# A change to a kernel

A Trainium2 kernel in raw Bass. Each change is traced through the code before it is run; then its result is given, and at the end why.

## The inputs

From the reference program:

~~~python
D_MODEL = 1024
BATCH = 1
SEQ = 512
DEPTH = 1
D_MIX = D_MODEL
ATTN_WIDTH = D_MIX // 2
HEAD_DIM = 64
N_HEADS = ATTN_WIDTH // HEAD_DIM
CONV_WIDTH = D_MIX - ATTN_WIDTH
CONV_GROUPS = CONV_WIDTH // HEAD_DIM
CONV_K = 31
D_IN = 3 * ATTN_WIDTH + N_HEADS + 2 * CONV_WIDTH
D_FF = int(math.ceil((8 * D_MODEL / 3) / 256) * 256)
Q_BLOCK = 128
N_MOD = 6
EPS = 1e-6
DEPTH_2 = 2
N_A_LAYERS = DEPTH_2 // 2
N_B_LAYERS = DEPTH_2 - N_A_LAYERS
M_EXPAND = 2
M_D_INNER = M_EXPAND * D_MODEL
M_HEADDIM = 64
M_HEADS = M_D_INNER // M_HEADDIM
M_GROUPS = 4
M_D_STATE = 128
M_D_CONV = 4
M_CHUNK = 128
M_CONV_DIM = M_D_INNER + 2 * M_GROUPS * M_D_STATE
M_IN_DIM = 2 * M_D_INNER + 2 * M_GROUPS * M_D_STATE + M_HEADS
SB_HEAD_DIM = 64
SB_HEADS = D_MODEL // SB_HEAD_DIM
SB_WIDTH = SB_HEADS * SB_HEAD_DIM
SB_BLOCK = 128
_drawn_inputs = setup_inputs
def setup_inputs(seed=0):
    out = dict(first_inputs(seed))
    for name, value in second_inputs(seed + 1).items():
        if name != "x":
            out[name + "_2"] = value
    return out
def setup_inputs(seed=0):
    import zlib
    import numpy as np
    out = dict(_drawn_inputs(seed))
    spreads = {}
    factors = {'conv_b': 8.0,
     'conv_ln_g': 3.706,
     'conv_ln_b': 8.0,
     'mix_pre_g': 2.847,
     'mix_post_g': 3.576,
     'ffn_pre_g': 2.721,
     'ffn_post_g': 4.053,
     'ada_b': 3.491,
     'ada_b_2': 4.789,
     'norm_g_2': 2.669,
     'm_conv_b_2': 8.0,
     'm_d_2': 11.914,
     'm_norm_g_2': 4.145,
     'kv_ada_b_2': 8.0,
     'kv_norm_g_2': 8.0}
    for name, (base, spread) in spreads.items():
        noise = np.random.default_rng([zlib.crc32(name.encode()), seed]).standard_normal(out[name].shape)
        drawn = base * np.exp(spread * noise) if base else spread * noise
        out[name] = __import__('jax').numpy.asarray(drawn.astype(out[name].dtype))
    for name, factor in factors.items():
        out[name] = (out[name] * factor).astype(out[name].dtype)
    return out
~~~

## The kernel

This version passes the check below. Parts that the changes do not touch are left out, as marked.

~~~python
from contextlib import ExitStack
import numpy as np
import concourse.bass as bass
from concourse import mybir
F32 = mybir.dt.float32
F32R = mybir.dt.float32r
ALU = mybir.AluOpType
ACT = mybir.ActivationFunctionType
AX = mybir.AxisListType
P = 128
S = 512
TB = S // P
D = 1024
KT = D // P
EPS = 1e-6
NEG = -1.0e30
AW = D // 2
HD = 64
H1 = AW // HD
CT = AW // P
CK = 31
DFF = 2816
FT = DFF // P
MI = 2 * D
MT = MI // P
MH = MI // HD
MG = 4
MN = 128
XT = (MI + 2 * MG * MN) // P
# ... lines 30 to 34 left out
FIRST = {}
NPAN = 0
for _name, _n in SEGS:
    FIRST[_name] = NPAN
    NPAN += _n
COUNT = dict(SEGS)
# ... lines 41 to 45 left out
ADA_FIRST = 10
# ... lines 47 to 54 left out
CST = dict(ident=0, upper=1, neg_after=2, neg_from=3, ones=4)
def at(c, i):
    return c + 2 * i
def pairs(e, n, body):
    if n // 2 >= 2:
        with e.Fori(0, n // 2) as i:
            for u in range(2):
                body(i, u)
    else:
        for i in range(n // 2):
            for u in range(2):
                body(i, u)
    if n % 2:
        body(n // 2, 0)
def build(nc, x_in, panels, ada, vecs, cst, w_f, w_dt, x_kept, ac_rows, out):
    ctx = ExitStack()
    with ctx:
        def sem(name):
            return ctx.enter_context(nc.semaphore(name))
        def sbuf(scope, name, shape, dt=F32):
            return scope.enter_context(nc.sbuf_tensor(name, shape, dt))
        x = sbuf(ctx, "x", [P, KT, S])
        hhi = sbuf(ctx, "hhi", [P, KT, S], F32R)
        hlo = sbuf(ctx, "hlo", [P, KT, S], F32R)
# ... lines 79 to 87 left out
        coef = sbuf(ctx, "coef", [P, 3, KT])
        eps = sbuf(ctx, "eps", [P, 1])
        ps = ctx.enter_context(nc.psum_tensor("ps", [P, 8, S], F32))
        MODB = 4
        ident = consts[:, CST["ident"], :]
        ones = consts[:, CST["ones"], :]
        def v(name, i=None, n=None):
            a, w = VEC[name]
            if i is None:
                return vec[:, a:a + w]
            return vec[:, a + i:a + i + (n or 1)]
        def m(name, n=KT):
            return mod[:, MOD[name]:MOD[name] + n]
        w_landed = [sem("w_landed0"), sem("w_landed1")]
        hi_split = sem("hi_split")
        lo_split = sem("lo_split")
        panels_used = sem("panels_used")
        pair_free = [sem("pair_free0"), sem("pair_free1")]
# ... lines 106 to 116 left out
        def load_panel(e, c, i):
            if c + (0 if isinstance(i, int) else 0) >= 2 or not isinstance(i, int):
                e.wait_ge(lo_split, at(c - 1, i))
            e.dma_start(raw[:, c % 2, :, :].rearrange("p t n -> p (t n)"),
                        panels[at(c, i)]).then_inc(w_landed[c % 2], 16)
# ... lines 122 to 126 left out
        def split_hi(e, c, i):
            e.wait_ge(w_landed[c % 2], (c // 2 + i + 1) * 16)
            if c >= 2 or not isinstance(i, int):
                e.wait_ge(panels_used, at(c - 1, i))
            e.activation(whi[:, c % 2, :, :], raw[:, c % 2, :, :], ACT.Copy).then_inc(hi_split, 1)
        def split_lo(e, c, i):
            e.wait_ge(hi_split, at(c + 1, i))
            e.tensor_tensor(wlo[:, c % 2, :, :], raw[:, c % 2, :, :], whi[:, c % 2, :, :].bitcast(F32),
                            ALU.subtract).then_inc(lo_split, 1)
# ... lines 136 to 146 left out
        def ada_columns(e, c, i):
            e.wait_ge(acc_ready, at(c + 1, i))
            for b in range(2):
                col = c * 2 + i * 4 + b
                mm = e.matmul(ps[:, MODB, col:col + 1] if isinstance(i, int) else ps[:, MODB, bass.ds(col, 1)],
                              ada_acc[:, c % 2, b * P:(b + 1) * P], ones[:, 0:1], start=True, stop=True)
            mm.then_inc(mod_done, 1)
# ... lines 154 to 157 left out
        PASSES = ((whi, 0), (whi, 1), (wlo, 0))
        def in_panel(e, c, qc, i, src, by_token):
            e.wait_ge(lo_split, at(c + 1, i))
            e.wait_ge(pair_free[qc % 2], qc // 2 + 1 + i)
            for b in range(TB if by_token else 2):
                for k in range(KT):
                    for n, (w, part) in enumerate(PASSES):
                        flags = dict(start=(k == 0 and n == 0), stop=(k == KT - 1 and n == 2))
                        if by_token:
                            o = ps[:, 2 * (qc % 2) + b // 2, (b % 2) * 256:(b % 2) * 256 + 256]
                            mm = e.matmul(o, src[part][:, k, b * P:(b + 1) * P],
                                          w[:, c % 2, 2 * k:2 * k + 2, :], **flags)
                        else:
                            mm = e.matmul(ps[:, 2 * (qc % 2) + b, :], w[:, c % 2, 2 * k + b, :],
                                          src[part][:, k, :], **flags)
            mm.then_inc(panels_used, 1)
        def out_projection(e, name, parts, ready=None):
            c0, n = FIRST[name], COUNT[name]
            per = n // len(parts)
            def panel(c, i, src, k0, first, last):
                e.wait_ge(lo_split, at(c + 1, i))
                for k2 in range(2):
                    for b in range(8):
                        for j, (w, part) in enumerate(PASSES):
                            rhs = (src[part][:, k0 + k2, :] if isinstance(i, int) else
                                   src[part][:, bass.ds(k0 + k2 + i * 4, 1), :])
                            mm = e.matmul(ps[:, b, :], w[:, c % 2, k2 * 8 + b, :], rhs,
# ... lines 185 to 187 left out
            for s, src in enumerate(parts):
                lo = 1 if s == 0 else 0
                hi = per - 1 if s == len(parts) - 1 else per
                base = c0 + s * per
# ... lines 192 to 196 left out
                if mid >= 4:
                    with e.Fori(0, mid // 2) as i:
                        for u in range(2):
                            panel(base + lo + u, i, src, 2 * (lo + u), False, False)
                    rest = range(lo + mid // 2 * 2, hi)
                else:
                    rest = range(lo, hi)
                for k in rest:
# ... lines 205 to 211 stand in the diff
                    load_panel(e, c0 + u + 4, i)
                if hi:
                    split_hi(e, c0 + u + 2, i)
                if lo:
                    split_lo(e, c0 + u + 2, i)
# ... lines 217 to 223 stand in the diff
        def out_block(name, parts):
# ... lines 225 to 299 stand in the diff
                            read_mod(dve, *mods)
# ... lines 301 to 357 stand in the diff
                                if k:
                                    lo(k - 1)
                            lo(KT - 1)
# ... lines 361 to 390 stand in the diff
                dve.memset(w[:].bitcast(F32), 0.0).then_inc(ws_ready, 1)
            dve.wait_ge(ws_ready, base + 2)
            dve.tensor_copy(whi_s[:, :, 0:n], raw_s[:, :, 0:n]).then_inc(ws_ready, 1)
            dve.wait_ge(ws_ready, base + 3)
            dve.tensor_tensor(wlo_s[:, :, 0:n], raw_s[:, :, 0:n], whi_s[:, :, 0:n].bitcast(F32),
                              ALU.subtract).then_inc(ws_ready, 1)
        def small_projection(pe, whi_s, wlo_s, ready):
            pe.wait_ge(ws_ready, ready)
            for k in range(KT):
                for n, (w, part) in enumerate(((whi_s, hhi), (whi_s, hlo), (wlo_s, hhi))):
                    mm = pe.matmul(ps[:, 5, :], w[:, k, :], part[:, k, :], start=(k == 0 and n == 0),
                                   stop=(k == KT - 1 and n == 2))
            mm.then_inc(small_done, 1)
# ... lines 404 to 432 left out
        with nc.Block() as block:
            @block.sync
            def _(sp):
                sp.dma_start(vec[:], vecs).then_inc(setup, 16)
                sp.dma_start(consts[:].rearrange("p a b -> p (a b)"), cst).then_inc(setup, 16)
                for c in range(2):
                    load_ada(sp, c, 0)
                sp.dma_start(x[:], x_in).then_inc(small_landed, 16)
                for c in range(2):
                    load_panel(sp, c, 0)
                for c in range(2, ADA_FIRST + 2):
                    load_ada(sp, c, 0)
                for c in range(2, 4):
                    load_panel(sp, c, 0)
            @block.scalar
# ... lines 448 to 453 stand in the diff
            def _(dve):
                dve.memset(eps[:], EPS).then_inc(pair_free[0], 1)
                dve.memset(coef[:], 0.0).then_inc(pair_free[1], 1)
                dve.wait_ge(ada_chain, 1)
                n = 1
                for c in range(ADA_FIRST):
# ... lines 460 to 476 left out
                split_lo(dve, 0, 0)
                split_lo(dve, 1, 0)
                dve.wait_ge(small_landed, 16)
            @block.tensor
            def _(pe):
# ... lines 482 to 488 stand in the diff
            u = sbuf(seg, "u", [P, CT, CK - 1 + S])
            cv = sbuf(seg, "cv", [P, CT, S])
            ncum = sbuf(seg, "ncum", [H1, S])
            sg = sbuf(seg, "sg", [P, 2, S])
            conv_step = sem("conv_step")
            lf_ready = sem("lf_ready")
            pad_ready = sem("pad_ready")
            def conv_taps(dve, n0, n1):
                for n in range(n0, n1):
                    j, tap = n % CT, n // CT
                    w = v("conv_w", j * CK + tap)
                    src = u[:, j, tap:tap + S]
# ... lines 501 to 508 left out
            with ExitStack() as tmp:
# ... lines 510 to 514 left out
                c0, q0, a0 = 0, 0, ADA_FIRST
                segs = [("conv", 4), ("q1", 2), ("k1", 2), ("v1", 2)]
                with nc.Block() as block:
                    @block.sync
                    def _(sp):
                        sp.dma_start(wf_raw[:].rearrange("p k n -> p (k n)"), w_f).then_inc(small_landed, 16)
                        def step(i, r):
                            load_panel(sp, c0 + r + 4, i)
                            load_ada(sp, a0 + r + 2, i)
                        pairs(sp, 10, step)
                    @block.gpsimd
                    def _(pool):
                        pairs(pool, 10, lambda i, r: ada_multiply(pool, a0 + r, i))
                    @block.scalar
                    def _(act):
                        at0 = 0
                        for name, n in segs:
                            def step(i, r, name=name, at0=at0):
# ... lines 533 to 543 left out
                                else:
                                    t = 2 * r + (CT if name == "k1" else 0)
                                    act.activation(qk[:, t:t + 2, :], bank, ACT.Copy,
                                                   scale=HD ** -0.5 if name == "q1" else 1.0
# ... lines 548 to 554 left out
                    def _(dve):
# ... lines 556 to 572 left out
                        dve.tensor_tensor(ft[:, 3, :], ft[:, 2, :], ft[:, 1, :], ALU.add).then_inc(lf_ready, 1)
                        dve.wait_ge(lf_ready, 2)
                        dve.tensor_tensor_scan(ncum[:], one_row[:], ft[:, 3, :], 0.0, ALU.mult,
                                               ALU.add).then_inc(lf_ready, 1)
                        dve.wait_ge(pair_free[0], 3)
                        dve.wait_ge(pair_free[1], 3)
                        for k in range(4, 10):
                            ada_sum(dve, a0 + k, 0)
                            split_lo(dve, k + 2, 0)
                            conv_taps(dve, (k - 4) * TAPS_EARLY // 6, (k - 3) * TAPS_EARLY // 6)
                    @block.tensor
                    def _(pe):
# ... lines 585 to 591 stand in the diff
                        for r in range(2):
                            in_panel(pe, 8 + r, 8 + r, 0, (hhi, hlo), True)
                            ada_columns(pe, a0 + 8 + r, 0)
            NU = TB * H1
            with ExitStack() as tmp:
# ... lines 597 to 606 left out
                A = {k: sem("a1_" + k) for k in ("s_done", "max", "nmax", "exp", "t_done", "pt_ready", "pv_done",
# ... lines 608 to 610 left out
                with nc.Block() as block:
# ... lines 612 to 698 left out
                    def _(dve):
# ... lines 700 to 746 left out
                        for j in range(CT):
                            dve.scalar_tensor_tensor(out=cv[:, j, :], in0=ps[:, 4, :], scalar=-1.0 / AW,
                                                     in1=cv[:, j, :], op0=ALU.mult,
                                                     op1=ALU.add).then_inc(A["centred"], 1)
                        dve.wait_ge(A["std"], 1)
                        dve.reciprocal(lrs[:], lstd[:]).then_inc(A["rstd"], 1)
                        dve.wait_ge(A["rstd"], 1)
                        for j in range(CT):
                            dve.scalar_tensor_tensor(out=cv[:, j, :], in0=cv[:, j, :], scalar=v("ln_g", j),
                                                     in1=lrs[:], op0=ALU.mult,
                                                     op1=ALU.mult).then_inc(A["scaled"], 1)
                        for j in range(CT):
                            dve.wait_ge(A["silu"], j + 1)
                            dve.tensor_copy(hhi[:, CT + j, :], lsq[:, j, :]).then_inc(A["chi"], 1)
                            dve.wait_ge(A["chi"], j + 1)
# ... lines 762 to 768 stand in the diff
            fg = sbuf(seg, "fg", [P, 2, S])
            g_ready = sem("g_ready")
            prod_ready = sem("prod_ready")
            fhi_ready = sem("fhi_ready")
            flo_ready = sem("flo_ready")
            c0, q0, a0 = FIRST["ffn_in"], 10, 20
            parts = [(0, ADA_C2 - a0), (ADA_C2 - a0, FT)]
            with nc.Block() as block:
                @block.sync
                def _(sp):
                    pairs(sp, FT, lambda i, r: (load_panel(sp, c0 + r + 4, i), load_ada(sp, a0 + r + 2, i)))
                @block.gpsimd
                def _(pool):
                    for lo, hi in parts:
                        pairs(pool, hi - lo, lambda i, r, lo=lo: ada_multiply(pool, a0 + lo + r, i))
                @block.scalar
                def _(act):
                    def step(i, r):
                        pair = (q0 + r) % 2
                        act.wait_ge(panels_used, at(c0 + r + 1, i))
                        act.activation(fg[:, pair, :], ps[:, 2 * pair, :], ACT.Silu).then_inc(g_ready, 1)
                        split_hi(act, c0 + r + 2, i)
                    pairs(act, FT, step)
                @block.vector
                def _(dve):
                    def step(i, r):
# ... lines 795 to 803 left out
                        dve.tensor_tensor(flo[:, bass.ds(t, 1), :], fg[:, pair, :],
                                          fhi[:, bass.ds(t, 1), :].bitcast(F32),
                                          ALU.subtract).then_inc(pair_free[pair], 1)
                        split_lo(dve, c0 + r + 2, i)
                    pairs(dve, FT, step)
# ... lines 809 to 818 stand in the diff
            acT = sbuf(seg, "acT", [MH, S])
            state = sbuf(seg, "state", [P, MG, MI // MG])
            dt_seq = sem("dt_seq")
            x_stored = sem("x_stored")
            x_back = sem("x_back")
            G = {k: sem("g_" + k) for k in ("z", "gated", "sq", "ss", "std", "rs", "scaled", "hi", "lo")}
            c0, q0, a0 = FIRST["xbc"], 32, 42
            with ExitStack() as tmp:
# ... lines 827 to 835 left out
                with nc.Block() as block:
                    @block.sync
                    def _(sp):
                        sp.dma_start(wd_raw[:].rearrange("p k n -> p (k n)"), w_dt).then_inc(small_landed, 16)
                        sp.dma_start(x_kept, x[:]).then_inc(x_stored, 16)
                        pairs(sp, XT // 2 - 2, lambda i, r: (load_panel(sp, c0 + r + 4, i),
                                                             load_ada(sp, a0 + r + 2, i)))
                        for r in range(2):
                            load_panel(sp, c0 + r + 4, XT // 4 - 1)
                    @block.gpsimd
                    def _(pool):
                        pairs(pool, XT // 2, lambda i, r: ada_multiply(pool, a0 + r, i))
                    @block.scalar
                    def _(act):
                        act.activation(aneg[:, 0:1], v("a_log")[0:MH, :], ACT.Exp).then_inc(dt_seq, 1)
                        def step(i, r):
# ... lines 852 to 868 left out
                    def _(dve):
# ... lines 870 to 872 left out
                        def step(i, r):
# ... lines 874 to 896 left out
                        dve.tensor_tensor(dtT[:], dtt[:, 2, :], dtt[:, 1, :], ALU.add).then_inc(dt_seq, 1)
# ... lines 898 to 901 left out
                        for c in range(TB):
                            w = slice(c * P, (c + 1) * P)
                            dve.tensor_tensor_scan(acT[:, w], one_row[:, w], dtt[:, 3, w], 0.0, ALU.mult,
                                                   ALU.add).then_inc(dt_seq, 1)
# ... lines 906 to 913 stand in the diff
            NN = TB * NB
            c0, q0 = FIRST["z"], 44
            QUARTERS = [range(2 * n, 2 * n + 2) if n < NB else range(n + NB, n + NB + 1) if n < 3 * NB else range(0)
# ... lines 917 to 923 left out
            def norm_part(dve, g):
                dve.wait_ge(G["std"], g + 1)
                dve.reciprocal(state[:, g, :], state[:, g, :]).then_inc(G["rs"], 1)
# ... lines 927 to 942 left out
            with ExitStack() as tmp:
# ... lines 944 to 960 left out
                with nc.Block() as block:
# ... lines 962 to 1115 left out
                    def _(pool):
                        for n in range(NN):
                            c, b = n // NB, n % NB
                            pool.wait_ge(M["dec"], n + 1)
                            pool.wait_ge(M["cbm"], c + 1)
                            pool.tensor_tensor(dec[:, n % 2, :, :], dec[:, n % 2, :, :],
                                               cb[:, b // 2, :].unsqueeze(1).to_broadcast([P, HB, P]),
                                               ALU.mult).then_inc(M["mat"], 1)
                    @block.vector
                    def _(dve):
# ... lines 1126 to 1147 left out
                        for c in range(TB):
# ... lines 1149 to 1197 left out
                            if c < TB - 1:
                                for g in range(MG):
# ... lines 1200 to 1203 left out
                                    else:
# ... lines 1205 to 1209 left out
                                        dve.tensor_tensor(state[:, g, :], state[:, g, :], ps[:, 4 + g % 2, :],
                                                          ALU.add).then_inc(M["state"], 1)
            y2 = (sbuf(seg, "y2hi", [P, KT, S], F32R), sbuf(seg, "y2lo", [P, KT, S], F32R))
            c0 = FIRST["m_out"]
            with nc.Block() as block:
# ... lines 1215 to 1227 stand in the diff
                    norm_part(dve, 3)
# ... lines 1229 to 1235 stand in the diff
                def _(pe):
                    out_projection(pe, "m_out", [(hhi, hlo), y2], ready=(G["lo"], MT))
        with ExitStack() as seg:
            k2 = sbuf(seg, "k2", [P, KT, S])
            v2 = sbuf(seg, "v2", [P, TB, D])
            q2 = sbuf(seg, "q2", [P, KT, S])
            z2 = sbuf(seg, "z2", [P, KT, S])
            with ExitStack() as tmp:
# ... lines 1244 to 1250 stand in the diff
                with nc.Block() as block:
                    @block.sync
                    def _(sp):
                        for r in range(2):
                            load_ada(sp, NADA - 2 + r, 0)
                        stream(sp, "k2", load=True)
                        stream(sp, "v2", load=True)
                        stream(sp, "q2", load=True)
                        stream(sp, "z2", load=True)
                    @block.gpsimd
                    def _(pool):
                        for r in range(2):
                            ada_multiply(pool, NADA - 2 + r, 0)
                    @block.scalar
                    def _(act):
                        for s, (name, by_token, _) in enumerate(segs):
                            def step(i, r, s=s, name=name):
                                pair = (q0 + r) % 2
                                act.wait_ge(panels_used, at(c0 + 4 * s + r + 1, i))
                                bank = ps[:, 2 * pair:2 * pair + 2, :]
# ... lines 1271 to 1274 left out
                                else:
                                    dst = {"k2": k2, "q2": q2, "z2": z2}[name]
                                    act.activation(dst[:, bass.ds(2 * r + i * 4, 2), :], bank,
                                                   ACT.Silu if name == "z2" else ACT.Copy,
                                                   scale=HD ** -0.5 if name == "q2" else 1.0
# ... lines 1280 to 1284 left out
                    def _(dve):
                        for r in range(2):
                            ada_sum(dve, NADA - 2 + r, 0)
                        pairs(dve, 16, lambda i, r: split_lo(dve, c0 + r + 2, i))
                        read_mod(dve, NADA - 2, NADA)
                    @block.tensor
                    def _(pe):
                        for s, (_, by_token, src) in enumerate(segs):
# ... lines 1293 to 1299 stand in the diff
                keep = sbuf(tmp, "keep", [P, 2, S])
                rest = sbuf(tmp, "rest", [P, 2, S + 1])
                zero = sbuf(tmp, "zero", [P, S])
                am = sbuf(tmp, "am", [P, 2, S])
                amt = sbuf(tmp, "amt", [P, 2, S])
                o2 = sbuf(tmp, "o2", [P, 2, D])
                og = sbuf(tmp, "og", [P, 2, 4, P])
                B = {k: sem("b_" + k) for k in ("zero", "z_done", "sig", "keep", "rest", "am", "t_done", "amt",
                                                "pv_done", "o_ready", "ot_done", "og", "ohi", "olo")}
                units = [(qb, h) for qb in range(TB) for h in range(H2)]
                with nc.Block() as block:
                    @block.tensor
                    def _(pe):
# ... lines 1313 to 1322 left out
                        def turn(n):
# ... lines 1324 to 1327 left out
                            for kb in range(qb + 1):
                                mm = pe.transpose(ps[:, 2 + n % 2, kb * P:(kb + 1) * P],
# ... lines 1330 to 1397 left out
                    def _(pool):
                        for n, (qb, h) in enumerate(units):
                            nk = (qb + 1) * P
                            pool.wait_ge(B["rest"], n + 1)
                            if n >= 2:
                                pool.wait_ge(B["t_done"], n - 1)
                            pool.tensor_tensor(am[:, n % 2, 0:nk], sig[:, n % 2, 0:nk], rest[:, n % 2, 1:nk + 1],
                                               ALU.mult).then_inc(B["am"], 1)
# ... lines 1406 to 1479 left out
        mix_post=_tiles(g["mix_post_g"]), ffn_pre=_tiles(g["ffn_pre_g"]), ffn_post=_tiles(g["ffn_post_g"]),
        conv_w=g["conv_w"][0].reshape(CK, CT, P).transpose(2, 1, 0).reshape(P, CT * CK),
        conv_b=_tiles(g["conv_b"]), ln_g=_tiles(g["conv_ln_g"]), ln_b=_tiles(g["conv_ln_b"]),
        norm2=_tiles(g["norm_g_2"]),
# ... lines 1484 to 1486 left out
        final=_tiles(g["final_g_2"]), b_f=_padded(g["b_f"][0]), dt_bias=_padded(g["m_dt_bias_2"][0]),
# ... lines 1488 to 1510 left out
~~~

## The check

Each version is built for the chip and then run in the instruction-level simulator with its race detector on. The run must end, and the outputs must be finite and agree with the reference within bounds. A version can fail by a data race, a semaphore race, a deadlock, NaN or inf, wrong values, a read of memory that it has not written, or a refusal by the build. The simulator fills memory that was never written with NaN and refuses most reads of bytes that still belong to an earlier tile.

## Change 1, to the kernel above

~~~diff
--- before.py
+++ after.py
@@ -205,7 +205,7 @@
                     panel(base + k, 0, src, 2 * k, False, False)
                 if s == len(parts) - 1:
                     panel(base + per - 1, 0, src, 2 * (per - 1), False, True)
-        def stream(e, name, *, load=False, hi=False, lo=False):
+        def stream(e, name, *, load=False, hi=False, lo=False, keep_last=0):
             c0, n = FIRST[name], COUNT[name]
             def step(i, u):
                 if load:
@@ -217,7 +217,7 @@
             ahead = 4 if load else 2
             whole = min(n, NPAN - ahead - c0)
             if whole == n:
-                pairs(e, n, step)
+                pairs(e, n - keep_last, step)
             else:
                 for k in range(whole):
                     step(k // 2, k % 2)
@@ -225,75 +225,96 @@
             with nc.Block() as block:
                 @block.sync
                 def _(sp):
-                    stream(sp, name, load=True)
+                    stream(sp, name, load=True, keep_last=1)
                 @block.scalar
                 def _(act):
-                    stream(act, name, hi=True)
+                    act.activation(warm[:], eps[:], ACT.Sqrt)
+                    stream(act, name, hi=True, keep_last=1)
                 @block.vector
                 def _(dve):
-                    stream(dve, name, lo=True)
+                    stream(dve, name, lo=True, keep_last=1)
                 @block.tensor
                 def _(pe):
                     out_projection(pe, name, parts)
-        nsem = {k: sem(k) for k in ("y_ready", "ysq_ready", "ss_used", "std_ready", "rs_ready", "scaled",
-                                    "x_new0", "x_new1", "sq_ready", "h0_ready", "hi_ready", "lo_ready", "coef_ready",
-                                    "out_ready", "out_stored")}
+        nsem = {k: sem(k) for k in ("y_kept", "sq_ready", "ss_used", "std_ready", "rs_ready", "scaled", "x_new0", "x_new1", "h0_ready", "hi_ready", "lo_ready",
+                                    "coef_ready", "out_ready", "out_stored")}
         done = {k: 0 for k in nsem}
-        def boundary(post, gate, targets, final=False, mods=None, room=None):
+        warm = sbuf(ctx, "warm", [P, 1])
+        ORDER = [7, 6, 0, 1, 2, 3, 4, 5]
+        def boundary(post, gate, targets, final=False, mods=None, room=None, panel=None, count=1, split=True):
+            N = nsem
+            normed = post not in (None, "none")
+            fresh = post != "none"
+            nt = len(targets)
+            def n_(name, count):
+                return N[name], base[name] + count
             base = dict(done)
-            N = nsem
-            rows = 8
             with ExitStack() as tmp:
-                y = sbuf(tmp, f"y{base['coef_ready']}_{base['sq_ready']}", [P, KT, S]) if post not in (None, "none") or final else None
+                tag = base["coef_ready"] + base["sq_ready"]
+                y = sbuf(tmp, f"y{tag}", [P, KT, S]) if normed or final else None
                 if room is None:
-                    room = sbuf(tmp, f"room{base['coef_ready']}_{base['sq_ready']}", [P, 6, S])
-                sq, h0 = room[:, 0:2, :], room[:, 2:4, :]
-                std, rs = room[:, 4, :], room[:, 5, :]
-                normed = post not in (None, "none")
-                fresh = post != "none"
-                nt = len(targets)
-                ss0 = base["ss_used"]
-                ss1 = ss0 + (rows if normed else 0)
-                st0 = base["std_ready"]
+                    room = sbuf(tmp, f"room{tag}", [P, 6, S])
+                sq, h0, rs = room[:, 0:3, :], room[:, 3:5, :], room[:, 5, :]
+                norms = ([0] if normed else []) + [1]
+                bank_of = {0: 7, 1: 6}
                 with nc.Block() as block:
+                    if split and panel:
+                        @block.sync
+                        def _(sp):
+                            load_panel(sp, panel[0] + 3, 0)
                     @block.scalar
                     def _(act):
-                        if normed:
+                        for s in norms:
+                            ssb = base["ss_used"] + (KT if s and normed else 0)
+                            for j, k in enumerate(ORDER):
+                                if s and fresh:
+                                    act.wait_ge(*n_(f"x_new{j % 2}", j // 2 + 1))
+                                if j >= 3 or ssb > base["ss_used"]:
+                                    act.wait_ge(N["ss_used"], ssb + j - 2)
+                                act.activation(sq[:, j % 3, :], x[:, k, :] if s else ps[:, k, :],
+                                               ACT.Square).then_inc(N["sq_ready"], 1)
+                            act.wait_ge(N["ss_used"], ssb + KT)
+                            act.activation(rs, ps[:, bank_of[s], :], ACT.Sqrt, bias=eps[:, 0:1],
+                                           scale=1.0 / D).then_inc(N["std_ready"], 1)
+                            if s == norms[0] and panel and split:
+                                split_hi(act, panel[0] + 1, 0)
+                        for t, (gain, sc, sh, thi, tlo) in enumerate(targets):
                             for k in range(KT):
-                                act.activation(y[:, k, :], ps[:, k, :], ACT.Copy).then_inc(N["y_ready"], 1)
-                            act.wait_ge(N["ss_used"], ss0 + rows)
-                            act.activation(std, ps[:, 0, :], ACT.Sqrt, bias=eps[:, 0:1],
-                                           scale=1.0 / D).then_inc(N["std_ready"], 1)
-                        for k in range(KT):
-                            if fresh:
-                                act.wait_ge(N[f"x_new{k % 2}"], base[f"x_new{k % 2}"] + k // 2 + 1)
-                            if k >= 2:
-                                act.wait_ge(N["ss_used"], ss1 + k - 1)
-                            elif normed:
-                                act.wait_ge(N["ss_used"], ss1)
-                            act.activation(sq[:, k % 2, :], x[:, k, :], ACT.Square).then_inc(N["sq_ready"], 1)
-                        act.wait_ge(N["ss_used"], ss1 + rows)
-                        if normed:
-                            act.wait_ge(N["rs_ready"], base["rs_ready"] + 1)
-                        act.activation(std, ps[:, int(normed), :], ACT.Sqrt, bias=eps[:, 0:1],
-                                       scale=1.0 / D).then_inc(N["std_ready"], 1)
-                        for t in range(nt):
-                            gain, sc, sh, thi, tlo = targets[t]
-                            for k in range(KT):
-                                act.wait_ge(N["h0_ready"], base["h0_ready"] + t * KT + k + 1)
+                                act.wait_ge(*n_("h0_ready", t * KT + k + 1))
                                 act.activation(thi[:, k, :], h0[:, k % 2, :], ACT.Identity,
                                                bias=m(sh)[:, k:k + 1]).then_inc(N["hi_ready"], 1)
                     @block.tensor
                     def _(pe):
-                        if normed:
+                        for s in norms:
+                            bank = bank_of[s]
+                            if normed and not s:
+                                pe.wait_ge(*n_("y_kept", 1))
+                            if normed and s:
+                                pe.wait_ge(*n_("scaled", 2))
+                            elif fresh and s:
+                                pe.wait_ge(*n_("x_new1", 1))
+                            for j in range(KT):
+                                pe.wait_ge(*n_("sq_ready", (KT if s and normed else 0) + j + 1))
+                                pe.matmul(ps[:, bank, :], ones, sq[:, j % 3, :], start=j == 0,
+                                          stop=j == KT - 1).then_inc(N["ss_used"], 1)
+                        if panel:
+                            c, qc = panel
+                            pe.wait_ge(pair_free[qc % 2], qc // 2 + 1)
+                            pe.wait_ge(lo_split, c + 1)
+                            if fresh:
+                                for r in range(2):
+                                    pe.wait_ge(*n_(f"x_new{r}", KT // 2))
+                            thi, tlo = targets[0][3:]
                             for k in range(KT):
-                                pe.wait_ge(N["ysq_ready"], base["ysq_ready"] + k + 1)
-                                pe.matmul(ps[:, 0, :], ones, sq[:, k % 2, :], start=k == 0,
-                                          stop=k == KT - 1).then_inc(N["ss_used"], 1)
-                        for k in range(KT):
-                            pe.wait_ge(N["sq_ready"], base["sq_ready"] + k + 1)
-                            pe.matmul(ps[:, int(normed), :], ones, sq[:, k % 2, :], start=k == 0,
-                                      stop=k == KT - 1).then_inc(N["ss_used"], 1)
+                                pe.wait_ge(*n_("lo_ready", k + 1))
+                                for b in range(2):
+                                    for n, (w, part) in enumerate(PASSES):
+                                        mm = pe.matmul(ps[:, 2 * (qc % 2) + b, :], w[:, c % 2, 2 * k + b, :],
+                                                       (thi, tlo)[part][:, k, :], start=(k == 0 and n == 0),
+                                                       stop=(k == KT - 1 and n == 2), skip_group_check=True)
+                            mm.then_inc(panels_used, 1)
+                            for r in range(1, count):
+                                in_panel(pe, c + r, qc + r, 0, (thi, tlo), False)
                     @block.vector
                     def _(dve):
                         if mods:
@@ -301,57 +322,58 @@
                             dve.wait_ge(mod_read, read_counts[mods])
                         if normed:
                             dve.tensor_tensor(coef[:, 0, :], v(post), m(gate), ALU.mult).then_inc(N["coef_ready"], 1)
-                            for k in range(KT):
-                                dve.wait_ge(N["y_ready"], base["y_ready"] + k + 1)
-                                if k >= 2:
-                                    dve.wait_ge(N["ss_used"], ss0 + k - 1)
-                                dve.tensor_tensor(sq[:, k % 2, :], y[:, k, :], y[:, k, :],
-                                                  ALU.mult).then_inc(N["ysq_ready"], 1)
-                            dve.wait_ge(N["std_ready"], st0 + 1)
-                            dve.reciprocal(rs, std).then_inc(N["rs_ready"], 1)
-                            dve.wait_ge(N["rs_ready"], base["rs_ready"] + 1)
-                            dve.wait_ge(N["coef_ready"], base["coef_ready"] + 1)
-                            for k in range(KT):
-                                dve.scalar_tensor_tensor(out=y[:, k, :], in0=y[:, k, :], scalar=coef[:, 0, k:k + 1],
-                                                         in1=rs, op0=ALU.mult,
+                        for t, (gain, sc, sh, thi, tlo) in enumerate(targets):
+                            dve.scalar_tensor_tensor(out=coef[:, 1 + t, :], in0=m(sc), scalar=1.0, in1=gain,
+                                                     op0=ALU.add, op1=ALU.mult).then_inc(N["coef_ready"], 1)
+                        if normed:
+                            dve.wait_ge(*n_("sq_ready", 1))
+                            dve.tensor_copy(y[:, ORDER[0], :], ps[:, ORDER[0], :]).then_inc(N["y_kept"], 1)
+                            dve.wait_ge(*n_("std_ready", 1))
+                            dve.reciprocal(rs, rs).then_inc(N["rs_ready"], 1)
+                            dve.wait_ge(*n_("rs_ready", 1))
+                            dve.wait_ge(*n_("y_kept", 1))
+                            dve.wait_ge(*n_("coef_ready", 1))
+                            for j, k in enumerate(ORDER):
+                                dve.scalar_tensor_tensor(out=y[:, k, :], in0=ps[:, k, :] if j else y[:, k, :],
+                                                         scalar=coef[:, 0, k:k + 1], in1=rs, op0=ALU.mult,
                                                          op1=ALU.mult).then_inc(N["scaled"], 1)
-                                if k % 2:
-                                    dve.wait_ge(N["scaled"], base["scaled"] + k + 1)
+                                if j % 2:
+                                    dve.wait_ge(*n_("scaled", j + 1))
                                     dve.tensor_tensor(x[:, k, :], x[:, k, :], y[:, k, :],
                                                       ALU.add).then_inc(N["x_new1"], 1)
                         elif fresh:
-                            for k in range(KT):
+                            for j, k in enumerate(ORDER):
                                 dve.scalar_tensor_tensor(out=x[:, k, :], in0=ps[:, k, :], scalar=m(gate)[:, k:k + 1],
                                                          in1=x[:, k, :], op0=ALU.mult,
-                                                         op1=ALU.add).then_inc(N[f"x_new{k % 2}"], 1)
+                                                         op1=ALU.add).then_inc(N[f"x_new{j % 2}"], 1)
+                        if panel and split:
+                            split_lo(dve, panel[0] + 1, 0)
                         if fresh:
                             for r in range(2):
-                                dve.wait_ge(N[f"x_new{r}"], base[f"x_new{r}"] + KT // 2)
-                        dve.wait_ge(N["std_ready"], st0 + (2 if normed else 1))
+                                dve.wait_ge(*n_(f"x_new{r}", KT // 2))
                         if normed:
-                            dve.wait_ge(N["scaled"], base["scaled"] + KT)
-                        dve.reciprocal(rs, std).then_inc(N["rs_ready"], 1)
-                        dve.wait_ge(N["rs_ready"], base["rs_ready"] + (2 if normed else 1))
+                            dve.wait_ge(*n_("scaled", KT))
+                        dve.wait_ge(*n_("std_ready", len(norms)))
+                        dve.reciprocal(rs, rs).then_inc(N["rs_ready"], 1)
+                        dve.wait_ge(*n_("rs_ready", len(norms)))
                         if final:
                             for k in range(KT):
                                 dve.scalar_tensor_tensor(out=y[:, k, :], in0=x[:, k, :], scalar=v("final", k),
                                                          in1=rs, op0=ALU.mult,
                                                          op1=ALU.mult).then_inc(N["out_ready"], 1)
-                        for t in range(nt):
-                            gain, sc, sh, thi, tlo = targets[t]
-                            dve.scalar_tensor_tensor(out=coef[:, 1 + t, :], in0=m(sc), scalar=1.0, in1=gain,
-                                                     op0=ALU.add, op1=ALU.mult).then_inc(N["coef_ready"], 1)
-                            dve.wait_ge(N["coef_ready"], base["coef_ready"] + (1 if normed else 0) + t + 1)
+                        for t, (gain, sc, sh, thi, tlo) in enumerate(targets):
+                            if not t:
+                                dve.wait_ge(*n_("coef_ready", normed + nt))
                             def lo(k):
                                 n = t * KT + k
-                                dve.wait_ge(N["hi_ready"], base["hi_ready"] + n + 1)
+                                dve.wait_ge(*n_("hi_ready", n + 1))
                                 dve.scalar_tensor_tensor(out=tlo[:, k, :], in0=h0[:, k % 2, :],
                                                          scalar=m(sh)[:, k:k + 1], in1=thi[:, k, :].bitcast(F32),
                                                          op0=ALU.add, op1=ALU.subtract).then_inc(N["lo_ready"], 1)
                             for k in range(KT):
                                 n = t * KT + k
                                 if n >= 2:
-                                    dve.wait_ge(N["lo_ready"], base["lo_ready"] + n - 1)
+                                    dve.wait_ge(*n_("lo_ready", n - 1))
                                 dve.scalar_tensor_tensor(out=h0[:, k % 2, :], in0=x[:, k, :],
                                                          scalar=coef[:, 1 + t, k:k + 1], in1=rs,
                                                          op0=ALU.mult, op1=ALU.mult).then_inc(N["h0_ready"], 1)
@@ -361,30 +383,23 @@
                     if normed:
                         @block.gpsimd
                         def _(pool):
-                            for k in range(0, KT, 2):
-                                pool.wait_ge(N["scaled"], base["scaled"] + k + 1)
+                            for j in range(0, KT, 2):
+                                k = ORDER[j]
+                                pool.wait_ge(*n_("scaled", j + 1))
                                 pool.tensor_tensor(x[:, k, :], x[:, k, :], y[:, k, :],
                                                    ALU.add).then_inc(N["x_new0"], 1)
                     if final:
                         @block.sync
                         def _(sp):
                             for k in range(KT):
-                                sp.wait_ge(N["out_ready"], base["out_ready"] + k + 1)
+                                sp.wait_ge(*n_("out_ready", k + 1))
                                 sp.dma_start(out[k], y[:, k, :]).then_inc(N["out_stored"], 16)
                             sp.wait_ge(N["out_stored"], 16 * KT)
-            done["y_ready"] += KT * normed
-            done["ysq_ready"] += KT * normed
-            done["ss_used"] = ss1 + rows
-            done["std_ready"] += 1 + normed
-            done["rs_ready"] += 1 + normed
-            done["scaled"] += KT * normed
-            done["x_new0"] += KT // 2 * fresh
-            done["x_new1"] += KT // 2 * fresh
-            done["sq_ready"] += KT
-            done["h0_ready"] += KT * nt
-            done["hi_ready"] += KT * nt
-            done["lo_ready"] += KT * nt
-            done["coef_ready"] += nt + normed
+            for name, n in (("y_kept", normed), ("sq_ready", KT * len(norms)), ("ss_used", KT * len(norms)),
+                            ("std_ready", len(norms)), ("rs_ready", len(norms)), ("scaled", KT * normed), ("x_new0", KT // 2 * fresh),
+                            ("x_new1", KT // 2 * fresh), ("h0_ready", KT * nt), ("hi_ready", KT * nt),
+                            ("lo_ready", KT * nt), ("coef_ready", nt + normed)):
+                done[name] += n
         read_counts = {(0, ADA_FIRST): 1, (10, 20): 2, (20, 42): 3, (42, 54): 4, (54, 56): 5}
         def split_small(dve, whi_s, wlo_s, raw_s, n, base):
             for w in (whi_s, wlo_s):
@@ -448,6 +463,7 @@
             def _(act):
                 act.wait_ge(setup, 32)
                 act.activation(cs[:].rearrange("p a b -> p (a b)"), vec[:, 0:2 * KT], ACT.Silu).then_inc(ada_chain, 1)
+                act.activation(warm[:], eps[:], ACT.Sqrt)
                 split_hi(act, 0, 0)
                 split_hi(act, 1, 0)
             @block.vector
@@ -482,7 +498,8 @@
                 pe.wait_ge(setup, 32)
                 for c in range(ADA_FIRST):
                     ada_columns(pe, c, 0)
-        boundary("none", None, [(v("mix_pre"), "sc1", "sh1", hhi, hlo)], mods=(0, ADA_FIRST))
+        boundary("none", None, [(v("mix_pre"), "sc1", "sh1", hhi, hlo)], mods=(0, ADA_FIRST),
+                 panel=(0, 0), split=False)
         with ExitStack() as seg:
             qk = sbuf(seg, "qk", [P, 2 * CT, S])
             vt = sbuf(seg, "vt", [P, TB, AW])
@@ -585,7 +602,8 @@
                         def step(i, r):
                             in_panel(pe, r, r, i, (hhi, hlo), False)
                             ada_columns(pe, a0 + r, i)
-                        pairs(pe, 4, step)
+                        ada_columns(pe, a0, 0)
+                        pairs(pe, 3, lambda i, r: step(i, 1 + r))
                         small_projection(pe, wf_hi, wf_lo, 4)
                         pairs(pe, 4, lambda i, r: (in_panel(pe, 4 + r, 4 + r, i, (hhi, hlo), False),
                                                    ada_columns(pe, a0 + 4 + r, i)))
@@ -762,7 +780,7 @@
                             dve.tensor_tensor(hlo[:, CT + j, :], lsq[:, j, :], hhi[:, CT + j, :].bitcast(F32),
                                               ALU.subtract).then_inc(A["clo"], 1)
             out_block("wo", [(hhi, hlo)])
-        boundary("mix_post", "g1", [(v("ffn_pre"), "sc2", "sh2", hhi, hlo)])
+        boundary("mix_post", "g1", [(v("ffn_pre"), "sc2", "sh2", hhi, hlo)], panel=(FIRST["ffn_in"], 10))
         with ExitStack() as seg:
             fhi = sbuf(seg, "fhi", [P, FT, S], F32R)
             flo = sbuf(seg, "flo", [P, FT, S], F32R)
@@ -809,10 +827,11 @@
                     read_mod(dve, 20, 42)
                 @block.tensor
                 def _(pe):
-                    pairs(pe, FT, lambda i, r: (in_panel(pe, c0 + r, q0 + r, i, (hhi, hlo), False),
-                                                ada_columns(pe, a0 + r, i)))
+                    ada_columns(pe, a0, 0)
+                    pairs(pe, FT - 1, lambda i, r: (in_panel(pe, c0 + 1 + r, q0 + 1 + r, i, (hhi, hlo), False),
+                                                    ada_columns(pe, a0 + 1 + r, i)))
             out_block("ffn_out", [(fhi, flo)])
-        boundary("ffn_post", "g2", [(v("norm2", 0, KT), "msc", "msh", hhi, hlo)])
+        boundary("ffn_post", "g2", [(v("norm2", 0, KT), "msc", "msh", hhi, hlo)], panel=(FIRST["xbc"], 32))
         with ExitStack() as seg:
             xbc = sbuf(seg, "xbc", [P, XT, S])
             dtT = sbuf(seg, "dtT", [MH, S])
@@ -906,8 +925,10 @@
                     @block.tensor
                     def _(pe):
                         small_projection(pe, wd_hi, wd_lo, 8)
-                        pairs(pe, XT // 2, lambda i, r: (in_panel(pe, c0 + r, q0 + r, i, (hhi, hlo), False),
-                                                         ada_columns(pe, a0 + r, i)))
+                        ada_columns(pe, a0, 0)
+                        pairs(pe, XT // 2 - 1,
+                              lambda i, r: (in_panel(pe, c0 + 1 + r, q0 + 1 + r, i, (hhi, hlo), False),
+                                            ada_columns(pe, a0 + 1 + r, i)))
             GH = MH // MG
             HB = 4
             NB = MH // HB
@@ -1215,13 +1236,13 @@
                 @block.sync
                 def _(sp):
                     sp.dma_start(x[:], x_kept).then_inc(x_back, 16)
-                    stream(sp, "m_out", load=True)
+                    stream(sp, "m_out", load=True, keep_last=1)
                 @block.scalar
                 def _(act):
                     hi_part(act, 2, y2)
                     split_hi(act, c0 + 2, 0)
                     hi_part(act, 3, y2)
-                    for k in range(1, MT // 2):
+                    for k in range(1, MT // 2 - 1):
                         split_hi(act, c0 + k + 2, 0)
                 @block.vector
                 def _(dve):
@@ -1229,7 +1250,7 @@
                     lo_part(dve, 2, y2)
                     split_lo(dve, c0 + 2, 0)
                     lo_part(dve, 3, y2)
-                    for k in range(1, MT // 2):
+                    for k in range(1, MT // 2 - 1):
                         split_lo(dve, c0 + k + 2, 0)
                     dve.wait_ge(x_back, 16)
                 @block.tensor
@@ -1244,7 +1265,8 @@
                 h2hi = sbuf(tmp, "h2hi", [P, KT, S], F32R)
                 h2lo = sbuf(tmp, "h2lo", [P, KT, S], F32R)
                 boundary(None, "mg", [(v("kv_norm"), "kvsc", "kvsh", hhi, hlo),
-                                      (v("norm2", KT, KT), "ssc", "ssh", h2hi, h2lo)], room=z2)
+                                      (v("norm2", KT, KT), "ssc", "ssh", h2hi, h2lo)], room=z2,
+                         panel=(FIRST["k2"], 52), count=2)
                 c0, q0 = FIRST["k2"], 52
                 segs = [("k2", False, (hhi, hlo)), ("v2", True, (hhi, hlo)), ("q2", False, (h2hi, h2lo)),
                         ("z2", False, (h2hi, h2lo))]
@@ -1293,7 +1315,9 @@
                             if s == 1:
                                 for r in range(2):
                                     ada_columns(pe, NADA - 2 + r, 0)
-                            pairs(pe, 4, lambda i, r: in_panel(pe, c0 + 4 * s + r, q0 + 4 * s + r, i, src, by_token))
+                            skip = 0 if s else 2
+                            pairs(pe, 4 - skip, lambda i, r: in_panel(pe, c0 + 4 * s + skip + r,
+                                                                      q0 + 4 * s + skip + r, i, src, by_token))
             NU = TB * H2
             with ExitStack() as tmp:
                 sig = sbuf(tmp, "sig", [P, 2, S])
~~~

### Trace

1. The hunks, in order.
- `stream` gains `keep_last`, and `pairs` runs `n - keep_last` trips. It touches `w_landed`, `hi_split`, `lo_split`.
- `out_block` keeps one panel back on SP, ACT and DVE, and ACT gains `act.activation(warm[:], eps[:], ACT.Sqrt)`.
- `nsem` drops `y_ready` and `ysq_ready` and adds `y_kept`. New `warm` [P,1] and `ORDER`. `room` splits into `sq` (3 slots), `h0` (2), `rs` (1).
- `boundary`: squares come straight from PSUM, sums go to banks 7 and 6, and the next panel's matmuls and splits are included. The `done` counts are rewritten.
- Setup block: ACT gains the same Sqrt of `eps` into `warm`.
- The first, second and third boundaries and the k2 boundary gain `panel=`, and the following PE loops start one or two panels later.
- `m_out`: last load, hi split and lo split held back.

2. Held-back panel. With base c' = the next FIRST, the old stream's last trip did load c'+3, split_hi c'+1 and split_lo c'+1. The boundary now does `load_panel(sp, panel[0] + 3, 0)`, `split_hi(act, panel[0] + 1, 0)` and `split_lo(dve, panel[0] + 1, 0)`. The load waits `lo_split` >= c'+2, which that split_lo supplies. Split_hi waits `panels_used` >= c', met by the out projection. The out projection's last panel waits `lo_split` >= c', and the shortened stream ends on split_lo c', which makes the count c'+1. An odd trip count works: 3 runs (0,0), (0,1), (1,0). For `m_out`, `range(1, MT // 2 - 1)` ends at k=6, so split c0+8 = c' is the last. Closed.

3. First boundary. `norms` is [1], and `split=False` since the setup block already splits panels 0 and 1. PE sums into bank 6; the panel uses banks 0 and 1 after `pair_free[0]` >= 1 and `lo_split` >= 1. Each k waits `lo_ready` k+1, and lo(k) itself waited `hi_ready`, so both operands are written. `panels_used` becomes 1. The next block starts with `ada_columns(pe, a0, 0)` and then panels 1, 2, 3: `pairs(3)` gives (c=1,i=0), (c=2,i=0), (c=1,i=1). The last is panel 3, with `pair_free[1]` >= 2 and `lo_split` >= 4. Closed.

4. Normed boundary, square slots. Trip j=3 of s=0 waits `ss_used` >= base+1, which frees slot 0. Trip j=7 waits base+5, which frees slot 1 of j=4. For s=1, j=0 waits ssb-2 = base+6, although slot 0 was last used by j=6, whose matmul is number 7. Is that too weak? Before it ACT executed `act.wait_ge(N["ss_used"], ssb + KT)` = base+8, so all readers are done. Closed by that wait.

5. PSUM banks in the normed boundary. ACT squares bank 7 first (ORDER[0]); DVE waits `sq_ready` 1, copies bank 7 to `y` and increments `y_kept`; PE waits that before writing bank 7. ACT then squares bank 6, 0, ... while PE writes 7, so these are different banks. DVE reads the other banks only after `std_ready` 1, when ACT has finished its squares and its read of bank 7. PE's second sum goes to bank 6 after `scaled` 2, by which time j=1 (k=6) has been read. The panel writes banks 0 and 1 (qc=10, 32) after both `x_new` counts reach 4, and every `scaled` read precedes those. Closed.

6. `rs` reuse. ACT's second Sqrt overwrites `rs` after `ss_used` base+16, which needs all eight x squares, hence all `x_new`, hence all `scaled` reads of `rs`. DVE waits `std_ready` 2 before `reciprocal(rs, rs)`. The operands `in0=ps`, `in1=rs` put only one tensor input in PSUM, which VectorE allows. Closed.

7. k2 boundary. `post=None`: fresh, not normed. j=0 reads bank 7, j=1 bank 6. PE waits `x_new1` >= 1 before writing bank 6. Panel qc=52 wants `pair_free[0]` >= 27, and qc=53 wants `pair_free[1]` >= 27; pairs 50 and 51 of the z panels supply count 27 for each (26 earlier panels plus the memset). The second panel waits `lo_split` c+2, given by the boundary's split_lo. The later block skips 2 panels for s=0. Closed.

8. FFN and xbc PE loops. `pairs(21)` with c0+1+r: i=0 needs `pair_free[1]` >= 6 for q 11 and `pair_free[0]` >= 7 for q 12; the trailing body(10,0) is panel 21. xbc: 11 trips end at body(5,0), panel 11. Closed.

9. The added Sqrt in the setup block. Who writes `eps`, and what orders that before ACT's read? The writer is in the same block, on another engine: `dve.memset(eps[:], EPS).then_inc(pair_free[0], 1)`. ACT's program there is `act.wait_ge(setup, 32)`, the Silu into `cs`, then `act.activation(warm[:], eps[:], ACT.Sqrt)`, then the two `split_hi` calls. `setup` is raised to 32 by the two SP loads, `vec` and `consts`, and SP waits for nothing before issuing them. So no path leads from the memset to the Sqrt. `ada_chain` runs the other way: ACT increments it and DVE waits on it after its memsets. That orders DVE's later work after the Silu, and does not tell ACT that the memset finished. `pair_free[0]` carries the memset's completion, and ACT does not wait on it before this line. The Trainium skill's overview states that engines run in parallel and synchronize only through semaphores, and that unsynced concurrent access to the same memory is a hazard.

10. Could timing close it? The DMAs take about two microseconds, so the memset very likely lands first and the value read would be good. That is luck of timing, not an ordering edge, so NaN is unlikely but the race detector sees a DVE write and an ACT read of the same four bytes per partition with no order. Before this change `eps` was first read in `boundary`, a later block, so the missing edge is new.

11. The other warm Sqrts, in `out_block`, read `eps` blocks later, after DVE's memset was followed through `pair_free[0]` waits by PE and later work. `warm` is written only by ACT in the printed lines and never read. Those add no cross-engine conflict.

12. Weighing. The restructured boundary's counts and banks close. The only fault found is the setup block's read of `eps`, which sits at the very start, does not depend on the schedule for its lack of an edge, and comes before any other changed code. The forecast is a data race between `dve.memset(eps[:], EPS)` and `act.activation(warm[:], eps[:], ACT.Sqrt)`.

Verdict before the run: it fails with a data race (chance of passing: 7 in 100).

### Result

The version failed with a data race.

~~~text
RaceCondition: Single-core race (core 0)
READ(eps) without proper synchronization with prior op WRITE(eps) which is DVE instruction #1, but this READ is only synchronized with DVE instructions through #0.
Prior Instruction I-94 : DVE Memset out=[dt.float32@eps_set:[[1, 128], [1, 1]]] mode=Const constant=897988541  update:S[pair_free0]++1
Current Instruction I-87 : ACT Activation out=[dt.float32@warm_set:[[1, 128], [1, 1]]] in=[dt.float32@eps_set:[[1, 128], [1, 1]], 0, 1, 0] func=ActivationFunctionType.Sqrt 
~~~

## Trying a fix

Step 9 found it: the prior WRITE(eps), the DVE Memset raising `pair_free0`, and the current READ, ACT's Sqrt into `warm`, are that step's pair. ACT needs `pair_free[0]` >= 1 first; the `out_block` Sqrt comes later on ACT and inherits that order.

~~~diff
--- before.py
+++ after.py
@@ -464,4 +464,5 @@
                 act.wait_ge(setup, 32)
                 act.activation(cs[:].rearrange("p a b -> p (a b)"), vec[:, 0:2 * KT], ACT.Silu).then_inc(ada_chain, 1)
+                act.wait_ge(pair_free[0], 1)
                 act.activation(warm[:], eps[:], ACT.Sqrt)
                 split_hi(act, 0, 0)
~~~

The memset is DVE's first instruction and waits for nothing, so the added wait is always met and gives the Sqrt a completed write of `eps`. No count or size changes. The first boundary already counts this increment as 1, and later ones come in later blocks. The main risk is a second fault in the rewritten boundary, hidden so far because the race came first; its printed slots, banks and counts close. Chance of passing: 86 in 100.

The patched version passed the check.

The pass confirms that the wait on `pair_free[0]` removes the reported race and that no second fault stops this check; the patched version was not run on a chip. It supplies the missing order and keeps every Sqrt. It gives up only the Sqrt's freedom to start before the memset, and holds the two `split_hi` calls behind it. That later increments "come in later blocks" guesses at the setup block's left-out lines 460 to 476.

## Why change 1 failed

The rule comes from the Trainium skill's overview: engines run in parallel and only semaphores order them, so ACT must itself wait on something that follows the write. Before the change, ACT's setup stream did not read `eps` at all; the first read stood in a later block.

On a chip the order is equally missing, but no printed line reads `warm`. A stale value of `eps` would be computed and discarded, and the memset's own result is untouched. By the printed code only the checker objects (not run on a chip).

The trace in hindsight. Step 9 decided it, and both runs bear it out. Step 10 guessed that the DMAs' two microseconds let the memset land first; the runs do not measure that. That nothing printed reads `warm`, which bears on harm, is said only in step 11 and was not used to weigh the harm. Step 2's example of 3 trips is only an illustration, since the `COUNT` values are left out, and step 7's count of 26 rests partly on left-out lines. Step 11 gave no complete chain of waits to ACT for the later reads of `eps`. In the patched version the added wait gives ACT that order directly. Its pass supports the counts and banks closed in steps 2 to 8.

To carry over. When a change adds a read of a buffer that another engine writes, even in a dummy activation whose result is unused, check that a chain of semaphore waits leads from the write to the reading engine before that read. An unused result does not excuse an unordered read.
